# A change to a kernel

A Trainium2 kernel in raw Bass. Each change is traced through the code before it is run; then its result is given, and at the end why.

## The inputs

From the reference program:

~~~python
D_MODEL = 1024
BATCH = 1
SEQ = 512
DEPTH = 1
HEAD_DIM = 64
ROPE_THETA = 10000.0
EPS = 1e-6
NEG_INF = -1e30
DSW_WINDOWS = (128, 512, 2048)
DSW_DILATIONS = (1, 4, 16)
DSW_GROUPS = 3
DSW_HEADS_PER_GROUP = D_MODEL // 128
DSW_HEADS = DSW_GROUPS * DSW_HEADS_PER_GROUP
DSW_QKV_WIDTH = DSW_HEADS * HEAD_DIM
DSW_OUT_WIDTH = DSW_HEADS_PER_GROUP * HEAD_DIM
DIFF_HEADS = D_MODEL // (2 * HEAD_DIM)
DIFF_QK_WIDTH = DIFF_HEADS * 2 * HEAD_DIM
DIFF_V_WIDTH = DIFF_HEADS * 2 * HEAD_DIM
Q_BLOCK = 128
IN_WIDTHS = (DSW_QKV_WIDTH, DSW_QKV_WIDTH, DSW_QKV_WIDTH, DSW_OUT_WIDTH,
             DIFF_QK_WIDTH, DIFF_QK_WIDTH, DIFF_V_WIDTH, DIFF_V_WIDTH,
             2 * D_MODEL)
IN_WIDTH = sum(IN_WIDTHS)
kernel_name = "hybrid_dilated_diff_attention_block"
_drawn_inputs = setup_inputs
def setup_inputs(seed: int = 0) -> dict:
    key = jax.random.key(seed)
    ks = jax.random.split(key, 20)
    D = D_MODEL
    nrm = jax.random.normal
    x = nrm(ks[0], (BATCH, SEQ, D), jnp.float32)
    c = nrm(ks[1], (BATCH, D), jnp.float32)
    positions = (jnp.arange(SEQ, dtype=jnp.int32)[None, :]
                 + jax.random.randint(ks[2], (BATCH, 1), 0, 1024, dtype=jnp.int32))
    w_ada = nrm(ks[3], (DEPTH, D, 3 * D), jnp.float32) * (0.5 * D ** -0.5)
    b_ada = nrm(ks[4], (DEPTH, 3 * D), jnp.float32) * 0.02
    norm_pre = 1.0 + 0.01 * nrm(ks[5], (DEPTH, D), jnp.float32)
    w_in = nrm(ks[6], (DEPTH, D, IN_WIDTH), jnp.float32) * D ** -0.5
    lambda_q1 = nrm(ks[7], (DEPTH, HEAD_DIM), jnp.float32) * 0.1
    lambda_k1 = nrm(ks[8], (DEPTH, HEAD_DIM), jnp.float32) * 0.1
    lambda_q2 = nrm(ks[9], (DEPTH, HEAD_DIM), jnp.float32) * 0.1
    lambda_k2 = nrm(ks[10], (DEPTH, HEAD_DIM), jnp.float32) * 0.1
    diff_subln = 1.0 + 0.01 * nrm(ks[11], (DEPTH, 2 * HEAD_DIM), jnp.float32)
    w_proj_a = nrm(ks[12], (DEPTH, DSW_OUT_WIDTH, D), jnp.float32) * DSW_OUT_WIDTH ** -0.5
    w_proj_b = nrm(ks[13], (DEPTH, DIFF_V_WIDTH, D), jnp.float32) * DIFF_V_WIDTH ** -0.5
    w_out = nrm(ks[14], (DEPTH, D, D), jnp.float32) * D ** -0.5
    norm_post = 1.0 + 0.01 * nrm(ks[15], (DEPTH, D), jnp.float32)
    return {"x": x, "c": c, "positions": positions, "w_ada": w_ada, "b_ada": b_ada,
            "norm_pre": norm_pre, "w_in": w_in, "lambda_q1": lambda_q1, "lambda_k1": lambda_k1,
            "lambda_q2": lambda_q2, "lambda_k2": lambda_k2, "diff_subln": diff_subln,
            "w_proj_a": w_proj_a, "w_proj_b": w_proj_b, "w_out": w_out, "norm_post": norm_post}
def setup_inputs(seed=0):
    import zlib
    import numpy as np
    out = dict(_drawn_inputs(seed))
    spreads = {}
    factors = {'norm_pre': 8.0,
     'lambda_q1': 63.904,
     'lambda_k1': 64.0,
     'lambda_q2': 32.01,
     'lambda_k2': 49.104,
     'diff_subln': 64.0,
     'norm_post': 47.441}
    for name, (base, spread) in spreads.items():
        noise = np.random.default_rng([zlib.crc32(name.encode()), seed]).standard_normal(out[name].shape)
        drawn = base * np.exp(spread * noise) if base else spread * noise
        out[name] = __import__('jax').numpy.asarray(drawn.astype(out[name].dtype))
    for name, factor in factors.items():
        out[name] = (out[name] * factor).astype(out[name].dtype)
    return out
~~~

## The kernel

This version passes the check below. Parts that the changes do not touch are left out, as marked.

~~~python
from contextlib import ExitStack
import numpy as np
import concourse.bass as bass
from concourse import mybir
from concourse.alu_op_type import AluOpType as ALU
ACT = mybir.ActivationFunctionType
F32 = mybir.dt.float32
F32R = mybir.dt.float32r
BF16 = mybir.dt.bfloat16
I32 = mybir.dt.int32
AX_X = mybir.AxisListType.X
P = 128
D = 1024
S = 512
KT = D // P
NT = S // P
HD = 64
BW = 256
EPS = 1e-6
SCALE = HD ** -0.5
# ... lines 21 to 30 left out
N_WIN, N_DIFF = 6, 4
# ... lines 32 to 36 left out
        self.kind, self.which, self.weights, self.col, self.nk = kind, which, weights, col, nk
# ... lines 38 to 40 left out
        self.kind, self.which = block.kind, block.which
# ... lines 42 to 51 left out
def plan():
# ... lines 53 to 73 left out
    tiles, start_tick, tick = [], [], 0
# ... lines 75 to 82 left out
    tiles[1], tiles[2] = tiles[2], tiles[1]
    tiles[1].u, tiles[2].u = 1, 2
# ... lines 85 to 106 left out
    return blocks, tiles, start_tick, end, t0, steps
def build(nc, x, c, positions, w_ada, b_ada, norm_pre, w_in, lambda_q1, lambda_k1, lambda_q2,
          lambda_k2, diff_subln, w_proj_a, w_proj_b, w_out, norm_post, rope_rows, out):
    blocks, tiles, start_tick, END, T0, steps = plan()
    NB = len(blocks)
    def by_tick(items, at):
        found = {}
        for i in items:
            found.setdefault(at(i), []).append(i)
        return lambda t: found.get(t, [])
    tiles_done = by_tick(tiles, lambda t: t.last)
# ... lines 118 to 131 left out
    vt_at = by_tick([t for t in tiles if t.kind == "vt"], lambda t: free_turn(t.last + (1 if t.j else 2)))
# ... lines 133 to 148 left out
    prep_at = lambda t: prep.get(t, [])
# ... lines 150 to 163 left out
    for t in range(LAST_TICK + 1):
# ... lines 165 to 169 left out
            turned_no["ya", tt] = len(turned_no)
        for i in gate_row_at(t):
            turned_no["gate", i] = len(turned_no)
        for tile in vt_at(t):
# ... lines 174 to 179 stand in the diff
    vt_tiles = [t for t in tiles if t.kind == "vt"]
    tanh_no = ordinals(("zd", "za", "ga", "gb"))
    z_no = ordinals(("zd", "za"))
    g_no = ordinals(("ga", "gb"))
# ... lines 184 to 186 left out
    rope_at = by_tick([t for t in tiles if t.kind in "qk"], rope_tick)
    add_tick = lambda t: rope_tick(t) + (t.u >= 4)
    rope_add_at = by_tick([t for t in tiles if t.kind in "qk"], add_tick)
    rope_lo_at = by_tick([t for t in tiles if t.kind in "qk"], lambda t: add_tick(t) + 1)
    MIXED, n = {}, 0
    for t in tiles:
        if t.kind in "ab":
            MIXED[t.u] = n + 1
            n += 2 if t.kind == "b" else 1
    B_MIXED = {2 * t.which + t.j: MIXED[t.u] + 1 for t in tiles if t.kind == "b"}
    G_DONE = {(t.kind[1], t.which, t.j): g_no[t.u] + 1 for t in tiles if t.kind in ("ga", "gb")}
    Z_DONE = {2 * t.which + t.j: z_no[t.u] + 1 for t in tiles if t.kind == "zd"}
    DIFF_S0 = min(s.s for s in steps if s.group == 3)
    A_FIRST = min(t.b for t in tiles if t.kind == "a")
    B_FIRST = min(t.b for t in tiles if t.kind == "b")
    ROWS_AFTER, n = [], 0
    for stage in range(N_WIN):
# ... lines 204 to 207 left out
    for s in steps:
        COPIED_BEFORE[s.s] = n
        n += bool(s.copies)
    mults_of = {}
    for t in tiles:
        if t.kind in "qk":
            mults_of[t.which] = rope_no[t.u]
    v_of = {t.which: v_no[t.u] for t in tiles if t.kind == "v"}
    vt_of = {t.which: t.u for t in tiles if t.kind == "vt"}
    weights = {"in": w_in[0], "pa": w_proj_a[0], "pb": w_proj_b[0], "out": w_out[0]}
    scratch = nc.dram_tensor("window_rows", (N_WIN, S, OW), F32, kind="Internal").ap()
    trig_rows = nc.dram_tensor("trig_rows", (NT, HD // 2, 3, P), F32, kind="Internal").ap()
    with ExitStack() as ctx:
        def sb(name, shape, dt=F32, on=ctx):
            return on.enter_context(nc.sbuf_tensor(name, shape, dt))
        def sem(name):
            return ctx.enter_context(nc.semaphore(name))
        proj = ctx.enter_context(nc.psum_tensor("proj", [P, 4, S], F32))
# ... lines 226 to 228 left out
        def spare(name):
            scope = ExitStack()
            t = sb(name, [P, 4, BW], F32R, scope)
# ... lines 232 to 235 left out
        raw = sb("raw", [P, RAW, 4, BW])
        w_hi = sb("w_hi", [P, 2, KT, BW], F32R)
        w_lo = sb("w_lo", [P, 2, KT, BW], F32R)
        zd = sb("zd", [P, 8, S])
        scope = ExitStack()
        block2_hi = sb("block2_hi", [P, KT, BW], F32R, scope)
# ... lines 242 to 262 left out
        ada = [sb(f"ada_{ch}", [P, KT, 2, BW], on=begin) for ch in range(N_CH - 1)]
# ... lines 264 to 266 left out
        ada.append(sb("ada_last", [P, KT, 2, BW], on=second))
        first_raw = sb("first_raw", [P, RAW, 4, BW], on=second)
# ... lines 269 to 274 left out
        def stage_tensors(parity, on):
            return {
                "q": [sb(f"q_{w}{parity}", [P, 2, S], F32R, on) for w in ("hi", "lo")],
                "k": [sb(f"k_{w}{parity}", [P, 2, S], F32R, on) for w in ("hi", "lo")],
                "v": sb(f"v_{parity}", [P, NT, 2, BW], F32R, on),
# ... lines 280 to 288 left out
        cos_t = sb("cos_t", [P, S], on=early)
        sin_t = sb("sin_t", [P, S], on=early)
# ... lines 291 to 293 left out
        rope_o = sb("rope_o", [P, S], on=early)
# ... lines 295 to 300 left out
        rows_in = sb("rows_in", [P, N_WIN, OW], on=early)
        merged = sb("merged", [P, S], on=early)
        mstat = sb("mstat", [P, 12, 32], on=early)
        mix_in = sb("mix_in", [P, NT, N_WIN, 8], on=early)
# ... lines 305 to 313 left out
        stage_mem = lambda n: odd if n % 2 else even
# ... lines 315 to 332 left out
        out_stored = [sem(f"out_stored{i}") for i in range(2)]
        const_done = sem("const_done")
        pool_chain = sem("pool_chain")
        h_lo_done = sem("h_lo_done")
        h_lo_pool = sem("h_lo_pool")
# ... lines 338 to 344 stand in the diff
        yd_lo_done = sem("yd_lo_done")
        g_lo_done = sem("g_lo_done")
        act_tanh_c = sem("act_tanh_c")
        act_x_sq = sem("act_x_sq")
        act_sin = sem("act_sin")
# ... lines 350 to 355 left out
        rope_copied = sem("rope_copied")
        rope_hi_done = sem("rope_hi_done")
        v_hi_done = sem("v_hi_done")
# ... lines 359 to 374 left out
        lam_dots = sem("lam_dots")
        silu_done = sem("silu_done")
        first_cos_done = sem("first_cos_done")
        xt_dve = sem("xt_dve")
# ... lines 379 to 385 stand in the diff
        z_done = sem("z_done")
        gate_done = sem("gate_done")
        ab_mixed = sem("ab_mixed")
        max_done = sem("max_done")
# ... lines 390 to 406 left out
        pv_done = sem("pv_done")
# ... lines 408 to 413 left out
        def in_order(dst, tile):
            g = group_of(tile.which)
            if g in (1, 2):
                return [(dst.rearrange("p (c i) -> p i c", c=4),
                         lambda t: t.rearrange("p (i c) -> p i c", c=4))]
            pairs = orders(tile)
            if pairs is None:
                return [(dst, lambda t: t)]
            return [(dst[:, a:b], (lambda t, lo=lo, hi=hi: t[:, lo:hi])) for (a, b), (lo, hi) in pairs]
        def vt_parts(half, tile):
            return stage_mem(tile.which)["v"][:, :, half, tile.j * P:(tile.j + 1) * P]
        def w_place(half):
# ... lines 426 to 428 left out
            if b == 3:
                hi = odd["v"][:].rearrange("p t w e -> p (t w e)")
                lo = odd["k"][1 - h][:].rearrange("p j s -> p (j s)")
                return [w.rearrange("p (k n) -> p k n", k=4) for w in (hi[:, h * 4 * BW:(h + 1) * 4 * BW], lo)]
            if b <= NB:
                return [w[:, b % 2, 4 * h:4 * h + 4, :] for w in (w_hi, w_lo)]
            if b == NB + 1:
                flat = [w[:].rearrange("p m s -> p (m s)") for w in ya]
                return [w[:, h * 4 * BW:(h + 1) * 4 * BW].rearrange("p (k n) -> p k n", k=4) for w in flat]
            flat = [w[:].rearrange("p k s -> p (k s)") for w in (h_hi, h_lo)]
            at = (b - NB - 2) * KT * BW + h * 4 * BW
            return [w[:, at:at + 4 * BW].rearrange("p (k n) -> p k n", k=4) for w in flat]
        PASSES = ((0, 0), (0, 1), (1, 0))
        xt = zd
# ... lines 443 to 445 left out
        def piece_place(kk):
            at = 4 + 2 * (kk % 2)
            return zd[:, at:at + 2, :].rearrange("p a s -> p (a s)")
        def turn_place(k):
            return score[:, k, :] if k < 2 else proj[:, k - 2, :] if k < 6 else turned[:]
# ... lines 451 to 461 left out
                engine.wait_ge(h_lo_done, k + 1 if k < 2 else k - 1)
        def xt_wait(engine, k):
            if k in (4, 5):
                engine.wait_ge(xt_dve, k - 3)
            else:
                engine.wait_ge(xt_act, {6: 1, 2: 2, 7: 3, 3: 4}[k])
        def first_v(i):
            return score[:, i, :].rearrange("p (j e) -> p j e", j=2)
# ... lines 470 to 476 stand in the diff
        def cos_place(tile):
            n = rope_no[tile.u]
# ... lines 479 to 485 stand in the diff
                engine.wait_ge(first_swapped[n // 2], 64)
            else:
                engine.wait_ge(swapped[n % 4], 64 * (n // 4))
        def den0(s):
# ... lines 490 to 494 left out
        def _(sp):
            ada_rows = w_ada[0].rearrange("(a p) (r n) -> p a r n", p=P, r=3)
            def load_ada(ch, kk):
                sp.dma_start(ada[ch][:, kk, :, :], ada_rows[:, kk, 0:2, ch * BW:(ch + 1) * BW]).then_inc(ada_loaded[ch][kk], 16)
            def load_half(n):
# ... lines 500 to 502 left out
                name, col = (blocks[b].weights, blocks[b].col) if b < NB else ("out", (b - NB) * BW)
                src = weights[name].rearrange("(k p) n -> p k n", p=P)[:, 4 * h:4 * h + 4, col:col + BW]
# ... lines 505 to 531 left out
            for i in range(4):
                for table, a in ((cos_t, 2), (sin_t, i % 2)):
# ... lines 534 to 537 left out
            def swap_heads(tile):
                n = rope_no[tile.u]
                sp.wait_ge(rope_copied, n + 1)
                if n >= 6:
                    sp.wait_ge(rope_done, n - 1)
                at, other = rope_place(tile)
                for i in range(4):
                    j = i ^ 1
                    sp.dma_start(other[32 * i:32 * i + 32, :], at[32 * j:32 * j + 32, :]).then_inc(swapped[n % 4], 16)
            def store_rows(stage):
                sp.wait_ge(sums_copied, 4 * (stage + 1))
                dst = scratch[stage]
                if group_of(stage) == 0:
                    sp.dma_start(dst[HD:S - HD, :].rearrange("(t p) f -> p t f", p=P), rows_out[:, 1:NT, :]).then_inc(rows_stored, 16)
                    sp.dma_start(dst[S - HD:S, :], rows_out[0:HD, 0, :]).then_inc(rows_stored, 16)
                    sp.dma_start(dst[0:HD, :], rows_out[HD:P, 0, :]).then_inc(rows_stored, 16)
                else:
                    sp.dma_start(dst.rearrange("(i c) f -> i c f", c=4), rows_out[:]).then_inc(rows_stored, 16)
            next_half = len(prep_at(-1)) + RAW
            for n in range(6, next_half):
                if n == 9:
                    for pair in range(2):
                        sp.wait_ge(rope_copied, 2 * pair + 2)
                        for i in range(4):
                            j = i ^ 1
                            sp.dma_start(zd[32 * i:32 * i + 32, 4 + 2 * pair:6 + 2 * pair, :],
                                         zd[32 * j:32 * j + 32, 2 * pair:2 * pair + 2, :]).then_inc(first_swapped[pair], 16)
# ... lines 565 to 568 left out
                    if tile.kind in "qk":
# ... lines 570 to 604 left out
            for tt in range(NT):
                for n_h, i in enumerate((1, 0)):
                    sp.wait_ge(out_done, 2 * tt + n_h + 1)
                    sp.dma_start(out[0, tt * P:(tt + 1) * P, i * S:(i + 1) * S],
                                 zd[:, 2 * (2 + tt % 2) + i, :]).then_inc(out_stored[tt % 2], 16)
# ... lines 610 to 614 left out
        def _(pool):
# ... lines 616 to 635 left out
            for tt in range(NT):
                pool.wait_ge(act_x_sq, tt + 1)
                link(nc.gpsimd.tensor_scalar(st[:, 4 + tt:5 + tt], st[:, tt:tt + 1], 1.0 / D, EPS, ALU.mult, ALU.add))
                nc.gpsimd.tensor_tensor(st[:, 8 + tt:9 + tt], st[:, 4 + tt:5 + tt], half_c[:, 0:1], ALU.pow).then_inc(x_pow_done, 1)
            def angles():
                pool.wait_ge(pos_loaded, 16 * (NT + 1))
                ts_, tt_ = nc.gpsimd.tensor_scalar, nc.gpsimd.tensor_tensor
                link(nc.gpsimd.tensor_copy(angle, pos.bitcast(I32)))
                link(ts_(angle, angle, rope_c[:, 0:1], None, ALU.mult))
                link(ts_(turns, angle, float(1 / (2 * np.pi)), ROUND, ALU.mult, ALU.add))
                link(ts_(turns, turns, ROUND, None, ALU.subtract))
                for part in TWO_PI:
                    link(ts_(complement, turns, part, None, ALU.mult))
                    link(tt_(angle, angle, complement, ALU.subtract))
# ... lines 650 to 652 left out
                link(ts_(turns, turns, 1.0, None, ALU.add))
                link(tt_(complement, angle, turns, ALU.mult))
                ts_(complement, complement, -1.0, float(np.pi / 2), ALU.mult, ALU.add).then_inc(angle_done, 1)
# ... lines 656 to 663 left out
            def cut_slice(n, k):
                hi, lo = w_place(halves[n])
                nc.gpsimd.tensor_tensor(lo[:, k, :], raw_place(n)[:, k, :], hi.bitcast(F32)[:, k, :],
                                        ALU.subtract).then_inc(w_lo_done, 1)
# ... lines 668 to 677 left out
            for k in (2, 3):
                pool.wait_ge(h_hi_done, k + 1)
                pool.wait_ge(h_f_done, k + 1)
                nc.gpsimd.tensor_tensor(h_lo[:, k, :], h_f[:, k % 2, :], h_hi[:, k, :].bitcast(F32),
                                        ALU.subtract).then_inc(h_lo_pool, 1)
            for part in FIRST_LO[2:]:
                for n, k in part:
                    pool.wait_ge(w_hi_done, n + 1)
                    cut_slice(n, k)
            for half in prep_at(-1)[6:]:
                cut_lo(half)
# ... lines 689 to 696 stand in the diff
                for s in pv_at(t - 1):
                    if s.last and s.group == 3:
                        n = diff_ends.index(s)
                        y = lambda i: ystat[:, i, :]
# ... lines 701 to 710 left out
                        link(ptt(y(4), y(4), y(7), ALU.add))
                        link(ptt(y(6), y(6), y(2), ALU.mult))
                        link(ptt(y(6), y(6), y(8), ALU.subtract))
# ... lines 714 to 725 left out
                for tt in mix_at(t - 2):
# ... lines 727 to 730 left out
                    link(nc.gpsimd.tensor_tensor(sum_, part(0), part(1), ALU.add))
                    nc.gpsimd.tensor_tensor(sum_, sum_, part(2), ALU.add).then_inc(merged_done, 1)
                if t == ya_split_tick:
                    for m in range(NT):
                        pool.wait_ge(ya_hi_done, m + 1)
                        nc.gpsimd.tensor_tensor(ya[1][:, m, :], za[:, m, :], ya[0][:, m, :].bitcast(F32),
                                                ALU.subtract).then_inc(ya_lo_done, 1)
                for tile in tiles_done(t - 1):
                    if tile.kind == "b":
                        n = 2 * tile.which + tile.j
                        pool.wait_ge(g_hi_done, n + 1)
                        nc.gpsimd.tensor_tensor(g_lo[:, n, :], gates[:, tile.which % 2, tile.j, :],
                                                g_hi[:, n, :].bitcast(F32), ALU.subtract).then_inc(g_lo_done, 1)
            for tile in tiles_done(LAST_TICK):
                if tile.kind == "b":
                    n = 2 * tile.which + tile.j
                    pool.wait_ge(g_hi_done, n + 1)
                    nc.gpsimd.tensor_tensor(g_lo[:, n, :], gates[:, tile.which % 2, tile.j, :],
                                            g_hi[:, n, :].bitcast(F32), ALU.subtract).then_inc(g_lo_done, 1)
# ... lines 750 to 754 left out
        def _(act):
# ... lines 756 to 767 left out
            def cut_hi(half):
# ... lines 769 to 774 left out
                if 4 <= b <= NB:
                    before = max(t.u for t in tiles if t.b == (b - 2 if b != 4 else 0))
                    act.wait_ge(proj_done, before + 1)
                elif b > NB:
                    act.wait_ge(proj_done, max(t.u for t in tiles if t.kind == ("a" if b == NB + 1 else "gb")) + 1)
                nc.scalar.activation(w_place(half)[0], raw_place(n), ACT.Copy).then_inc(w_hi_done, 1)
            for tt in range(2, NT):
                act.wait_ge(x_pow_done, tt + 1)
                nc.scalar.activation(x_in[:, tt, :], x_in[:, tt, :], ACT.Copy,
                                     scale=st[:, 8 + tt:9 + tt]).then_inc(x_norm_act, 1)
            def keep_x(k):
                act.wait_ge(x_turned, k + 1)
                nc.scalar.activation(xt[:, k, :], turn_place(k), ACT.Copy).then_inc(xt_act, 1)
# ... lines 788 to 826 left out
            for k in (6, 7):
                h_round(k)
                h_full(k)
            def rope_copy(tile):
                n = rope_no[tile.u]
# ... lines 832 to 838 stand in the diff
                if tile.which >= 2:
                    act.wait_ge(pv_done, last_step[tile.which - 2] + 1)
                act.wait_ge(rope_done, n + 1)
# ... lines 842 to 848 stand in the diff
                if tile.kind in "ab":
                    return
                act.wait_ge(proj_done, tile.u + 1)
                if tile.kind == "vt":
                    n = vt_no[tile.u]
                    if n >= 2:
                        act.wait_ge(t_filled, turned_no["vt", vt_tiles[n - 2].u] + 1)
                    nc.scalar.activation(head_sums[:, tile.j, :].rearrange("p (c i) -> p c i", c=4),
                                         bank.rearrange("p (i c) -> p c i", c=4), ACT.Copy).then_inc(vt_copied, 1)
                elif tile.kind == "v":
                    if tile.which >= 2:
                        act.wait_ge(pv_done, last_step[tile.which - 2] + 1)
                    dst = stage_mem(tile.which)["v"]
                    if tile.which == 0:
# ... lines 863 to 869 stand in the diff
                    nc.scalar.activation(za[:, 2 * tile.which + tile.j, :], bank, ACT.Tanh, scale=0.5).then_inc(tanh_done, 1)
                else:
                    slot = gates[:, tile.which % 2, 2 * (tile.kind == "gb") + tile.j, :]
                    if tile.which < 2:
                        act.wait_ge(pv_done, last_step[STAGES - 2] + 1)
                        act.wait_ge(rope_lo_done, mults_of[STAGES - 1] + 1)
# ... lines 876 to 878 left out
                    nc.scalar.activation(slot, bank, ACT.Tanh, scale=0.5).then_inc(tanh_done, 1)
# ... lines 880 to 898 left out
            def turned_hi(s):
# ... lines 900 to 902 left out
                nc.scalar.activation(at_hi[:, s.s % 2, :], turned[:], ACT.Copy).then_inc(t_hi_done, 1)
            def vt_hi(tile):
# ... lines 905 to 907 left out
                nc.scalar.activation(vt_parts(0, tile), turned[:].rearrange("p (c e) -> p c e", c=4),
                                     ACT.Copy).then_inc(vt_hi_done, 1)
# ... lines 910 to 917 left out
            def cut_y(n):
                act.wait_ge(t_read, turned_no["y", diff_ends[n].hd] + 1)
                nc.scalar.activation(yd_at(0, n), zd[:, n, :], ACT.Copy).then_inc(yd_hi_done, 1)
            for pair in range(2):
                cut_hi(halves[6 + pair])
                for tile in tiles[2 * pair:2 * pair + 2]:
# ... lines 924 to 927 left out
            for t in range(8, LAST_TICK + 1):
# ... lines 929 to 946 left out
                if t == ya_split_tick:
                    act.wait_ge(pv_done, last_step[STAGES - 2] + 1)
                    act.wait_ge(t_read, turned_no["ya", NT - 1] + 1)
                    act.wait_ge(rope_lo_done, mults_of[STAGES - 1] + 1)
                    for m in range(NT):
                        nc.scalar.activation(ya[0][:, m, :], za[:, m, :], ACT.Copy).then_inc(ya_hi_done, 1)
# ... lines 953 to 960 left out
                for tile in tiles_done(t):
                    if tile.kind == "b":
# ... lines 963 to 967 left out
                        nc.scalar.activation(g_hi[:, n, :], gates[:, tile.which % 2, tile.j, :], ACT.Copy).then_inc(g_hi_done, 1)
# ... lines 969 to 977 left out
        def _(dve):
# ... lines 979 to 983 left out
            tt_ = nc.vector.tensor_tensor
            ts_ = nc.vector.tensor_scalar
            stt = nc.vector.scalar_tensor_tensor
# ... lines 987 to 991 left out
            tt_(silu_c[:, 1, :], silu_c[:, 0, :], cols[:, 0:KT], ALU.mult).then_inc(silu_done, 1)
# ... lines 993 to 997 left out
            def sum_ada(ch, kk):
# ... lines 999 to 1001 left out
                if kk == 0:
                    if ch == 0:
                        dve.wait_ge(silu_done, 1)
                    elif ch == 1:
# ... lines 1006 to 1009 left out
                else:
                    dve.wait_ge(ada_used, KT * ch + kk)
                    ins = stt(out=kept if kk == KT - 1 else total, in0=ada[ch][:, kk, :, :],
                              scalar=silu_c[:, 1, kk:kk + 1], in1=total, op0=ALU.mult, op1=ALU.add)
                ins.then_inc(ada_used, 1)
            def modulate(ch):
                ks = slice(2 * ch, 2 * ch + 2)
                at = lambda first: cols[:, first + 2 * ch:first + 2 * ch + 2]
                dve.wait_ge(mod_done, ch + 1)
                link(tt_(ab[:, 0, ks], sums[:, 4 * ch:4 * ch + 2], at(16), ALU.add))
                link(stt(out=ab[:, 0, ks], in0=ab[:, 0, ks], scalar=1.0, in1=at(32), op0=ALU.add, op1=ALU.mult))
                tt_(ab[:, 1, ks], sums[:, 4 * ch + 2:4 * ch + 4], at(8), ALU.add).then_inc(ab_done, 1)
            def h_rest(k):
                dve.wait_ge(h_hi_done, k + 1)
                dve.wait_ge(h_f_done, k + 1)
                tt_(h_lo[:, k, :], h_f[:, k % 2, :], h_hi[:, k, :].bitcast(F32), ALU.subtract).then_inc(h_lo_done, 1)
# ... lines 1026 to 1061 left out
            def lambda_dots():
                dve.wait_ge(small_loaded, 64)
                for i in range(2):
                    link(nc.vector.tensor_tensor_reduce(out=junk[:, 0:HD], in0=lam_in[:, 2 * i, :], in1=lam_in[:, 2 * i + 1, :],
                                                        scale=1.0, scalar=0.0, op0=ALU.mult, op1=ALU.add,
                                                        accum_out=lam[:, i:i + 1]))
                nc.vector.tensor_copy(lam[:, 6:7], lam[:, 0:1]).then_inc(lam_dots, 1)
            def lambda_end():
                dve.wait_ge(act_lam, 1)
                link(tt_(lam[:, 4:5], lam[:, 2:3], lam[:, 3:4], ALU.subtract))
                link(ts_(lam[:, 5:6], lam[:, 4:5], LAMBDA_INIT, -1.0, ALU.add, ALU.mult))
                link(ts_(cols[:, 41:42], cols[:, 40:41], 1.0 - LAMBDA_INIT, None, ALU.mult))
            def first_cos(tile):
                n = rope_no[tile.u]
                dve.wait_ge(proj_done, tile.u + 1)
# ... lines 1077 to 1099 stand in the diff
                    ins = tt_(dst, view(cos_place(tile)), view(other), ALU.add)
                ins.then_inc(rope_done, 1)
            def rope_cut(tile):
                n = rope_no[tile.u]
                dve.wait_ge(rope_hi_done, n + 1)
# ... lines 1105 to 1111 stand in the diff
                        v = stage_mem(0)["v"][:, tile.j - 1:tile.j + 1, :, :]
                        tt_(v[:, :, 1, :], first_v(tile.j // 2), v[:, :, 0, :].bitcast(F32), ALU.subtract).then_inc(v_lo_done, 2)
# ... lines 1114 to 1120 stand in the diff
                    link(ts_(slot, slot, 0.5, 0.5, ALU.mult, ALU.add))
                    tt_(slot, bank, slot, ALU.mult).then_inc(z_done, 1)
                elif tile.kind in ("ga", "gb"):
                    slot = gates[:, tile.which % 2, 2 * (tile.kind == "gb") + tile.j, :]
                    dve.wait_ge(tanh_done, tanh_no[tile.u] + 1)
                    ts_(slot, slot, 0.5, 0.5, ALU.mult, ALU.add).then_inc(gate_done, 1)
                elif tile.kind in "ab":
# ... lines 1128 to 1130 left out
                    tt_(slot, bank, slot, ALU.mult).then_inc(ab_mixed, 1)
                    if tile.kind == "b":
                        dve.wait_ge(ab_mixed, MIXED[tile.u])
                        first = gates[:, tile.which % 2, tile.j, :]
                        tt_(first, first, slot, ALU.add).then_inc(ab_mixed, 1)
            def out_lo(half):
# ... lines 1137 to 1139 left out
                tt_(lo, raw[:, n % RAW, :, :], hi.bitcast(F32), ALU.subtract).then_inc(out_lo_done, 1)
# ... lines 1141 to 1155 left out
            def join(s):
# ... lines 1157 to 1160 left out
                link(stt(out=d[:, 6:7], in0=den0(s), scalar=lam[:, 5:6], in1=d[:, 4:5], op0=ALU.mult, op1=ALU.mult))
                stt(out=p0, in0=p1, scalar=d[:, 6:7], in1=p0, op0=ALU.mult, op1=ALU.add).then_inc(joined, 1)
            def turned_lo(s):
# ... lines 1164 to 1166 left out
                tt_(at_lo[:, s.s % 2, :], turned[:], at_hi[:, s.s % 2, :].bitcast(F32),
                    ALU.subtract).then_inc(t_read, 1)
            def vt_lo(tile):
                dve.wait_ge(vt_hi_done, vt_no[tile.u] + 1)
                tt_(vt_parts(1, tile), turned[:].rearrange("p (c e) -> p c e", c=4), vt_parts(0, tile).bitcast(F32),
                    ALU.subtract).then_inc(t_read, 1)
            def copy_sums(s):
                dve.wait_ge(pv_done, s.s + 1)
                if s.group == 3:
# ... lines 1176 to 1178 left out
                    at = 2 * P * (s.part % 2)
                    nc.vector.tensor_reduce(head_sums[:, s.hd % 2, s.part * P:(s.part + 1) * P],
                                            sums[:, at:at + 2 * P].rearrange("p (w e) -> p e w", w=2),
                                            AX_X, ALU.add).then_inc(sums_copied, 1)
                elif s.group == 0:
                    nc.vector.tensor_reduce(rows_out[:, 2 * s.part:2 * s.part + 2, (s.head - 1) * HD:(s.head + 1) * HD],
                                            sums[:].rearrange("p (w t e) -> p t e w", w=2, t=2),
                                            AX_X, ALU.add).then_inc(sums_copied, 1)
                else:
                    nc.vector.tensor_reduce(rows_out[:, :, s.head * HD:(s.head + 1) * HD],
                                            sums[:].rearrange("p (t w e) -> p t e w", t=NT, w=2),
                                            AX_X, ALU.add).then_inc(sums_copied, 1)
# ... lines 1191 to 1229 left out
            def gate_merged(tt):
# ... lines 1231 to 1233 left out
                tt_(part, turned[:].rearrange("p (m s) -> p m s", m=NT), part, ALU.mult).then_inc(t_read, 1)
# ... lines 1235 to 1247 left out
            for t in range(8, LAST_TICK + 1):
# ... lines 1249 to 1268 left out
                for kk in piece_at(t):
# ... lines 1270 to 1273 left out
                    else:
                        dve.wait_ge(piece_added, kk)
                        stt(out=gate_row[:], in0=piece, scalar=silu_c[:, 1, kk:kk + 1], in1=gate_row[:],
                            op0=ALU.mult, op1=ALU.add).then_inc(piece_added, 1)
# ... lines 1278 to 1298 left out
                for i in gate_row_at(t):
# ... lines 1300 to 1303 left out
                    tt_(r[:, 0, :], turned[:], r[:, 0, :], ALU.add).then_inc(t_read, 1)
# ... lines 1305 to 1310 left out
                if t > ya_split_tick and n_y < 6:
                    dve.wait_ge(yd_hi_done, n_y + 1)
                    tt_(yd_at(1, n_y), zd[:, n_y, :], yd_at(0, n_y).bitcast(F32), ALU.subtract).then_inc(yd_lo_done, 1)
                    n_y += 1
                for s in y_at(t):
                    if diff_ends.index(s) == 7:
                        for n in (6, 7):
                            dve.wait_ge(yd_hi_done, n + 1)
                            tt_(yd_at(1, n), zd[:, n, :], yd_at(0, n).bitcast(F32), ALU.subtract).then_inc(yd_lo_done, 1)
            dve.wait_ge(yd_lo_done, 8)
            dve.wait_ge(gate_row_done, 1)
            for tt in range(NT):
                if tt >= 2:
                    dve.wait_ge(out_stored[tt % 2], 32)
                for n_h, i in enumerate((1, 0)):
                    dve.wait_ge(out_squares, 2 * tt + n_h + 1)
                    if n_h == 1:
                        link(tt_(st[:, 32 + tt:33 + tt], st[:, 24 + 2 * tt:25 + 2 * tt], st[:, 25 + 2 * tt:26 + 2 * tt], ALU.add))
                        ts_(st[:, 36 + tt:37 + tt], st[:, 32 + tt:33 + tt], 1.0 / D, EPS, ALU.mult, ALU.add).then_inc(out_mean, 1)
# ... lines 1330 to 1334 left out
                for i in (1, 0):
                    at = zd[:, 4 + 2 * (tt % 2) + i, :]
                    stt(out=at, in0=at, scalar=st[:, 40 + tt:41 + tt], in1=zd[:, 2 * (tt % 2) + i, :],
                        op0=ALU.mult, op1=ALU.add).then_inc(out_done, 1)
        @block.tensor
        def _(pe):
            mm = nc.tensor.matmul
            def scores(s):
# ... lines 1343 to 1347 left out
                if s.part == 0 and s.head == 0:
                    pe.wait_ge(rope_lo_done, mults_of[s.stage] + 1)
# ... lines 1350 to 1356 left out
            def twin_scores(s, twin):
                both = (s, twin)
                if s.s == 0:
                    pe.wait_ge(const_done, 2)
                    pe.wait_ge(mask_done, 1)
                    pe.wait_ge(v_lo_done, 4)
                else:
                    pe.wait_ge(exp_done, s.s)
                if s.part == 0:
                    pe.wait_ge(rope_lo_done, mults_of[s.stage] + 1 if s.stage or s.head else 2)
# ... lines 1367 to 1374 left out
                for i in range(n_q):
# ... lines 1376 to 1382 left out
                    for at, key, n_k in keys:
                        for n, (a, b) in enumerate(PASSES):
                            for one in both:
                                ins = mm(score[:, one.s % 2, i * w + at:i * w + at + n_k],
# ... lines 1387 to 1389 left out
                                if n == 2 and i == n_q - 1 and (at, key, n_k) == keys[-1]:
# ... lines 1391 to 1403 left out
            def pv(s):
                pe.wait_ge(t_read, turned_no["step", s.s] + 1)
                if s.head == 0 and s.part == 0:
                    if s.stage in v_of:
                        pe.wait_ge(v_lo_done, v_of[s.stage] + 1)
# ... lines 1409 to 1412 left out
                v = stage_mem(s.stage)["v"]
# ... lines 1414 to 1453 left out
            def gate_sum(i):
                turn_bank(("gate", i))
                pe.wait_ge(piece_added, KT)
                mm(turned[:], ones[:], gate_row[:, i * S:(i + 1) * S], start=True, stop=True).then_inc(t_filled, 1)
# ... lines 1458 to 1465 stand in the diff
                elif old.kind == "v":
                    pe.wait_ge(v_lo_done, v_no[old.u] + 1)
                elif old.kind == "vt":
                    pe.wait_ge(vt_copied, vt_no[old.u] + 1)
                elif old.kind in ("zd", "za"):
                    pe.wait_ge(z_done, z_no[old.u] + 1)
                elif old.kind in ("ga", "gb"):
                    pe.wait_ge(tanh_done, tanh_no[old.u] + 1)
                else:
                    pe.wait_ge(ab_mixed, MIXED[old.u])
            def products(tile, ks):
                nk = tile.block.nk
                for k in ks:
# ... lines 1479 to 1484 left out
                        pe.wait_ge(ya_lo_done, k + 1)
                    for n, (a, b) in enumerate(PASSES):
                        if tile.kind == "v":
                            dst = bank_of(tile)
# ... lines 1489 to 1495 stand in the diff
                            elif tile.kind == "b":
                                right = yd_at(b, k)
                            else:
                                right = (h_hi, h_lo)[b][:, k, :]
                        ins = mm(dst, left, right, start=k == 0 and n == 0, stop=k == nk - 1 and n == 2,
# ... lines 1501 to 1509 left out
            def modulation(ch):
# ... lines 1511 to 1515 left out
                for i, side in enumerate((1, 0)):
                    for k in range(2):
                        at = 4 * ch + 2 * i + k
                        ins = mm(sums[:, at:at + 1], ada[ch][:, 0, side, k * P:(k + 1) * P], ones[:, 0:1],
# ... lines 1520 to 1526 left out
            def first_products(some, k):
                for n, (a, b) in enumerate(((0, 0), (1, 0), (0, 1))):
                    for tile in some:
# ... lines 1530 to 1535 left out
                        elif n == 1:
# ... lines 1537 to 1541 left out
                        ins = mm(bank_of(tile), left, right, start=k == 0 and n == 0 and (tile.kind != "v" or tile.j % 2 == 0),
# ... lines 1543 to 1556 left out
            qk0, v0 = tiles[0:4], tiles[4:8]
# ... lines 1558 to 1598 left out
            def out_products(tt, b, ks):
                col = (b - NB) * BW
                dst = proj[:, 2 * (tt % 2):2 * (tt % 2) + 2, :].rearrange("p a s -> p (a s)")[:, col:col + BW]
# ... lines 1602 to 1612 left out
            for tt in range(NT):
                if tt < 2:
                    pe.wait_ge(ab_mixed, MIXED[len(tiles) - 4 + 2 * tt + 1])
# ... lines 1616 to 1644 left out
~~~

## The check

Each version is built for the chip and then run in the instruction-level simulator with its race detector on. The run must end, and the outputs must be finite and agree with the reference within bounds. A version can fail by a data race, a semaphore race, a deadlock, NaN or inf, wrong values, a read of memory that it has not written, or a refusal by the build. The simulator fills memory that was never written with NaN and refuses most reads of bytes that still belong to an earlier tile.

## Change 1, to the kernel above

~~~diff
--- before.py
+++ after.py
@@ -174,6 +174,15 @@
             turned_no["vt", tile.u] = len(turned_no)
     def ordinals(kinds):
         return {t.u: n for n, t in enumerate(x for x in tiles if x.kind in kinds)}
+    bank_no, bank_before, n = {}, {}, 0
+    for t in tiles:
+        shares = t.kind == "v" and t.which >= N_WIN and t.j % 2
+        n -= bool(shares)
+        bank_no[t.u] = n % 4
+        if not shares:
+            bank_before[t.u] = max([o.u for o in tiles if o.u < t.u and bank_no.get(o.u) == n % 4 and not (o.which == 0 and o.kind == "v")],
+                                   default=None)
+        n += 1
     rope_no = ordinals("qk")
     v_no = ordinals("v")
     vt_no = ordinals(("vt",))
@@ -338,7 +347,7 @@
         x_pow_done = sem("x_pow_done")
         w_lo_done = sem("w_lo_done")
         out_lo_done = sem("out_lo_done")
-        rope_cos_done = sem("rope_cos_done")
+        rope_pool_done = sem("rope_pool_done")
         pow_done = sem("pow_done")
         merged_done = sem("merged_done")
         ya_lo_done = sem("ya_lo_done")
@@ -379,7 +388,7 @@
         x_norm_done = sem("x_norm_done")
         ab_done = sem("ab_done")
         ada_used = sem("ada_used")
-        rope_sin_done = sem("rope_sin_done")
+        rope_dve_done = sem("rope_dve_done")
         rope_done = sem("rope_done")
         rope_lo_done = sem("rope_lo_done")
         v_lo_done = sem("v_lo_done")
@@ -470,7 +479,7 @@
         def bank_of(tile):
             if tile.kind == "v" and tile.which == 0:
                 return score[:, tile.j // 2, (tile.j % 2) * BW:(tile.j % 2 + 1) * BW]
-            return proj[:, tile.u % 4, 0:BW] if tile.kind == "v" else proj[:, tile.u % 4, :]
+            return proj[:, bank_no[tile.u], (tile.j % 2) * BW:(tile.j % 2 + 1) * BW] if tile.kind == "v" else proj[:, bank_no[tile.u], :]
         def rope_place(tile):
             n = rope_no[tile.u]
             return (zd[:, n, :], zd[:, 4 + n, :]) if n < 4 else (rope_x2[:, n % 2, :], rope_s2[:, n % 2, :])
@@ -479,7 +488,7 @@
             return first_cos_x[:, n, :] if n < 4 else rope_place(tile)[0]
         def rope_sum(tile):
             n = rope_no[tile.u]
-            return zd[:, n, :] if n < 4 else rope_o[:]
+            return zd[:, n, :] if n < 4 else bank_of(tile) if tile.which >= N_WIN else rope_o[:]
         def swapped_wait(engine, tile):
             n = rope_no[tile.u]
             if n < 4:
@@ -689,8 +698,11 @@
             for t in range(8, LAST_TICK + 1):
                 for tile in rope_at(t) if t >= 12 else []:
                     swapped_wait(pool, tile)
-                    at = rope_place(tile)[0]
-                    nc.gpsimd.tensor_tensor(at, at, cos_t[:], ALU.mult).then_inc(rope_cos_done, 1)
+                    at, other = rope_place(tile)
+                    if tile.which >= N_WIN:
+                        nc.gpsimd.tensor_tensor(other, other, sin_t[:], ALU.mult).then_inc(rope_pool_done, 1)
+                    else:
+                        nc.gpsimd.tensor_tensor(at, at, cos_t[:], ALU.mult).then_inc(rope_pool_done, 1)
                 for half in prep_at(t):
                     if half[0] < NB:
                         cut_lo(half)
@@ -832,7 +844,7 @@
                 act.wait_ge(proj_done, tile.u + 1)
                 if n >= 6:
                     act.wait_ge(rope_done, n - 1)
-                nc.scalar.activation(rope_place(tile)[0], proj[:, tile.u % 4, :], ACT.Copy,
+                nc.scalar.activation(rope_place(tile)[0], proj[:, bank_no[tile.u], :], ACT.Copy,
                                      scale=SCALE if tile.kind == "q" else 1.0).then_inc(rope_copied, 1)
             def rope_cut(tile):
                 n = rope_no[tile.u]
@@ -842,7 +854,7 @@
                 dst = stage_mem(tile.which)[tile.kind][0]
                 nc.scalar.activation(dst[:, tile.j, :], rope_sum(tile), ACT.Copy).then_inc(rope_hi_done, 1)
             def leave_bank(tile):
-                bank = proj[:, tile.u % 4, :]
+                bank = proj[:, bank_no[tile.u], :]
                 if tile.kind in "qk":
                     rope_copy(tile)
                     return
@@ -863,7 +875,7 @@
                         if tile.j % 2:
                             nc.scalar.activation(dst[:, tile.j - 1:tile.j + 1, 0, :], first_v(tile.j // 2), ACT.Copy).then_inc(v_hi_done, 2)
                     else:
-                        nc.scalar.activation(dst[:, tile.j, 0, :], bank[:, 0:BW], ACT.Copy).then_inc(v_hi_done, 1)
+                        nc.scalar.activation(dst[:, tile.j, 0, :], bank_of(tile), ACT.Copy).then_inc(v_hi_done, 1)
                 elif tile.kind == "zd":
                     nc.scalar.activation(zd[:, 2 * tile.which + tile.j, :], bank, ACT.Tanh, scale=0.5).then_inc(tanh_done, 1)
                 elif tile.kind == "za":
@@ -1077,23 +1089,32 @@
                 dve.wait_ge(rope_copied, n + 1)
                 if n == 0:
                     dve.wait_ge(trig_loaded, 128)
-                stt(out=cos_place(tile), in0=proj[:, tile.u % 4, :], scalar=SCALE if tile.kind == "q" else 1.0, in1=cos_t[:],
+                stt(out=cos_place(tile), in0=proj[:, bank_no[tile.u], :], scalar=SCALE if tile.kind == "q" else 1.0, in1=cos_t[:],
                     op0=ALU.mult, op1=ALU.mult).then_inc(first_cos_done, 1)
             def rope_turn(tile):
                 n = rope_no[tile.u]
+                if tile.which >= N_WIN:
+                    dve.wait_ge(rope_copied, n + 1)
+                    bank = bank_of(tile)
+                    stt(out=bank, in0=bank, scalar=SCALE if tile.kind == "q" else 1.0, in1=cos_t[:],
+                        op0=ALU.mult, op1=ALU.mult).then_inc(rope_dve_done, 1)
+                    return
                 swapped_wait(dve, tile)
                 if n == 0:
                     dve.wait_ge(trig_loaded, 128)
                 at, other = rope_place(tile)
-                tt_(other, other, sin_t[:], ALU.mult).then_inc(rope_sin_done, 1)
+                tt_(other, other, sin_t[:], ALU.mult).then_inc(rope_dve_done, 1)
             def rope_add(tile):
                 n = rope_no[tile.u]
                 at, other = rope_place(tile)
-                dve.wait_ge(rope_sin_done, n + 1)
+                dve.wait_ge(rope_dve_done, n + 1)
                 if n < 4:
                     dve.wait_ge(first_cos_done, n + 1)
                 else:
-                    dve.wait_ge(rope_cos_done, n - 3)
+                    dve.wait_ge(rope_pool_done, n - 3)
+                if tile.which >= N_WIN:
+                    tt_(rope_sum(tile), bank_of(tile), other, ALU.add).then_inc(rope_done, 1)
+                    return
                 if n > 4:
                     dve.wait_ge(rope_lo_done, n)
                 for dst, view in in_order(rope_sum(tile), tile):
@@ -1105,7 +1126,7 @@
                 hi, lo = stage_mem(tile.which)[tile.kind]
                 tt_(lo[:, tile.j, :], rope_sum(tile), hi[:, tile.j, :].bitcast(F32), ALU.subtract).then_inc(rope_lo_done, 1)
             def leave_bank(tile):
-                bank = proj[:, tile.u % 4, :]
+                bank = proj[:, bank_no[tile.u], :]
                 if tile.kind == "v" and tile.which == 0:
                     if tile.j % 2:
                         dve.wait_ge(v_hi_done, v_no[tile.u] + 1)
@@ -1114,7 +1135,7 @@
                 elif tile.kind == "v":
                     dve.wait_ge(v_hi_done, v_no[tile.u] + 1)
                     v = stage_mem(tile.which)["v"]
-                    tt_(v[:, tile.j, 1, :], bank[:, 0:BW], v[:, tile.j, 0, :].bitcast(F32), ALU.subtract).then_inc(v_lo_done, 1)
+                    tt_(v[:, tile.j, 1, :], bank_of(tile), v[:, tile.j, 0, :].bitcast(F32), ALU.subtract).then_inc(v_lo_done, 1)
                 elif tile.kind in ("zd", "za"):
                     slot = (zd if tile.kind == "zd" else za)[:, 2 * tile.which + tile.j, :]
                     dve.wait_ge(tanh_done, tanh_no[tile.u] + 1)
@@ -1458,8 +1479,12 @@
             def bank_free(u):
                 if u < 8:
                     return
-                old = tiles[u - (8 if u < 12 else 4)]
-                if old.kind in "qk":
+                if u not in bank_before:
+                    return
+                old = tiles[bank_before[u]]
+                if old.kind in "qk" and old.which >= N_WIN:
+                    pe.wait_ge(rope_lo_done, rope_no[old.u] + 1)
+                elif old.kind in "qk":
                     pe.wait_ge(rope_copied, rope_no[old.u] + 1)
                     if old.u < 4:
                         pe.wait_ge(first_cos_done, rope_no[old.u] + 1)
@@ -1489,7 +1514,7 @@
                             left = (h_hi, h_lo)[a][:, k, tile.j * P:(tile.j + 1) * P]
                             right = w[b][:, k % 4, :]
                         else:
-                            dst = proj[:, tile.u % 4, :]
+                            dst = proj[:, bank_no[tile.u], :]
                             left = w[a][:, k % 4, tile.j * P:(tile.j + 1) * P]
                             if tile.kind == "a":
                                 right = ya[b][:, k, :]
~~~

### Trace

1. The diff, hunk by hunk.
 - `bank_no`, `bank_before`: a Python table from tile number to PSUM bank of `proj` (4 banks of 2 KiB), and to the tile that held that bank before. An odd `v` tile with `which >= N_WIN` (6) shares its predecessor's bank.
 - `rope_cos_done` becomes `rope_pool_done`; `rope_sin_done` becomes `rope_dve_done`.
 - `bank_of`: `v` tiles take columns `(j % 2) * 256` of bank `bank_no`; others take the whole bank.
 - `rope_sum`: for `which >= N_WIN` and n >= 4 the sum lies in the PSUM bank.
 - Pool: for late tiles multiplies `other` by `sin_t`, otherwise `at` by `cos_t`.
 - ScalarE `rope_copy`, `leave_bank`: bank index; the `v` copy reads `bank_of(tile)`.
 - VectorE `first_cos`, `rope_turn`, `rope_add`, `leave_bank`: late tiles do the cosine product in the bank, then the add into the bank.
 - PE `bank_free`: waits on `bank_before`; a late q/k tile is freed by `rope_lo_done`.
 - PE `products`: destination bank `bank_no`.

2. The table loop. `n` starts at 0; tiles 0 to 3 take banks 0 to 3, tiles 4 to 7 (v of stage 0, `which == 0`, hence not shared) take 0 to 3 nominally although `bank_of` places them in `score`. For tile 8, `bank_before` is the max `o.u < 8` with bank 0 that is not a stage-0 v: tile 0. The old code gave `8 - 8 = 0`. Tile 12: bank 0, candidates 0, 4 (excluded), 8, giving 8, as before with `12 - 4`. These agree.

3. A shared tile. Suppose an even v tile has n = k before it: `bank_no = k % 4`, then n = k+1. The odd one subtracts 1, takes `k % 4`, skips `bank_before`, then n = k+1. The pair uses one bank. `bank_before` for a later tile of the same bank is the max u, so the odd tile of the pair. Its wait is `v_lo_done >= v_no[odd] + 1`; VectorE cuts v in order, so the even tile is finished too. This needs the two v tiles to be adjacent in `tiles`; the tile list is built in left-out lines, and if j runs 0, 1, 2, 3 with adjacent u's the sharing is right. `u not in bank_before` returns early for the odd tile.

4. Does the odd tile's matmul clear the even tile's bits? The matmul in `products` reads `start=k == 0 and n == 0`, with no condition on `j % 2`. `first_products` has such a condition: `(tile.kind != "v" or tile.j % 2 == 0)`. The Trainium skill's PSUM page says `first_mm` clears the bits of the whole 2 KiB bank over the quadrants written, not the data. If the even tile's accumulation is finished before the odd tile's first matmul, its data stand and nothing more is added to it. `products(tile, ks)` takes one tile and a range of ks, so the interleaving of two tiles is decided by the caller, left out. With `for k in ks` per tile and tiles issued in u order, the groups run one after another, and the odd group's clear does no harm.

5. PSUM bank conflict within a shared bank. Question: does PE write columns 256:512 for the odd v tile while ScalarE reads columns 0:256 in `nc.scalar.activation(dst[:, tile.j, 0, :], bank_of(tile), ACT.Copy)`, and VectorE in `tt_(v[:, tile.j, 1, :], bank_of(tile), ...)`? The even tile's ScalarE read starts at `act.wait_ge(proj_done, tile.u + 1)`, which the even tile's last matmul raises. PE then starts the odd tile. In `bank_free(u)` for the odd tile: `if u not in bank_before: return`. No wait on `v_hi_done` or `v_lo_done` of the even tile.

6. Could another line order them? `leave_bank` on ScalarE is called by tick for tiles done in that tick; the even tile's evacuation waits only for its own `proj_done`. The printed waits of `pe` inside `products` concern weights and `ya_lo_done`; other waits in lines 1479 to 1484 are left out. PE's queue also holds `scores`, `pv` with `t_read`, which bear on other engines' progress; none of their waits names `v_hi_done`, and `pv` at `s.head == 0` and `s.part == 0` waits on `v_lo_done` for the whole stage. So the odd tile's 24 matmuls (8 k, 3 passes) run with the even tile's copy in flight: ScalarE's 256-element read, then VectorE's. The skill's PSUM page says two engines on one bank and quadrant at once raise `PSUM_COLLISION` whether or not the columns are disjoint.

7. Test that against the passing code's own habits. Stage-0 v tiles share `score` banks in pairs, and there the copy is made only at `if tile.j % 2`, for both halves at once: `dst[:, tile.j - 1:tile.j + 1, 0, :]` with `v_hi_done` raised by 2. That path avoids exactly this overlap. The new late v path copies each half on its own, at its own `proj_done`. The difference is real, and only left-out ticks could keep the two apart; ticks are not semaphores.

8. Late q/k: `rope_turn` on VectorE waits `rope_copied >= n + 1`, so ScalarE's read of the bank is over before the in-place `stt`. One PSUM tensor input (`bank`), `cos_t` in SBUF, fp32 output: legal. `rope_add` waits `rope_dve_done >= n + 1` and `rope_pool_done >= n - 3`; the counts rise once per tile in either branch, and Pool begins at tile n = 4. It reads `bank_of` and `other`, writes the bank. Pool touches only `other` and `sin_t`, both SBUF.

9. `rope_add` skips `rope_lo_done >= n` for late tiles because `rope_o` is not used. ScalarE `rope_cut` reads the bank after `rope_done >= n + 1`; VectorE's `rope_cut` waits `rope_hi_done >= n + 1`, then reads. `bank_free` then waits `rope_lo_done >= rope_no + 1`. Those accesses form a chain. `in_order` is skipped: group 3 tiles with plain order are implied, `group_of(s >= 6)` being 3 through `s.group == 3` for diff stages; `orders` is left out.

10. Deadlock: a late q/k bank is held until `rope_lo_done`, one or two ticks later than `rope_copied`. PE's `bank_free(u)` may block while ScalarE or VectorE need PE's later work; the chain copy, swap, Pool product, add, cut needs `pv_done >= last_step[which - 2] + 1` in ScalarE's `rope_cut`. Those pv steps stand on PE's queue; whether they come before the blocked matmul depends on the left-out schedule. Step reuse of `rope_x2[n % 2]` is still guarded by `rope_done >= n - 1`, and the swap's wait is likewise the same. No printed line shows a cycle.

11. Weighing. The rope accesses in PSUM close on `rope_copied`, `rope_dve_done`, `rope_done`, `rope_hi_done` and `rope_lo_done`. The shared v bank does not close: the odd tile's matmuls follow the even tile's in PE order with no wait, while ScalarE and VectorE read the even half of the same bank. The forecast is a PSUM bank conflict reported as a race; a deadlock through longer bank holding is a lesser possibility, and a pass remains possible if left-out waits hold the odd tile back.

Verdict before the run: it fails with a data race (chance of passing: 35 in 100).

### Result

The version failed with a data race.

~~~text
PsumBankConflict: PSUM bank conflict (core 0): Activation READ(proj) and the earlier PE WRITE(proj) both use PSUM bank 0, partitions 0-31, and nothing orders them: the earlier instruction is PE instruction #2070 and engine Activation is only synchronized with PE instructions through #2050.
Prior Instruction I-7384 :  PE Matmult out=[dt.float32@proj_set+256:[[2048, 128], [1, 256]]] in=[dt.float32r@w_lo_set+1536:[[4096, 128], [1, 256]], dt.float32r@h_hi_set+3200:[[4096, 128], [1, 128]]] start_tensor_calc=False stop_tensor_calc=False tile_size=(128, 128) tile_position=(0, 0) 
Current Instruction I-2312 : ACT Activation wait:S[pv_done]>=28 out=[dt.float32r@v_0_set:[[2048, 128], [1, 256]]] in=[dt.float32@proj_set:[[2048, 128], [1, 256]], 0, 1, 0] func=ActivationFunctionType.Copy  update:S[v_hi_done]++1
~~~

## Trying a fix

Step 5 names it: PE #2070 is the odd tile (k = 6, j = 1, columns from 256), while ScalarE copies the even half, ordered only through #2050. Copying and cutting both halves after the odd tile, as stage 0 does, needs no new PE wait.

~~~diff
--- before.py
+++ after.py
@@ -876,5 +876,9 @@
                             nc.scalar.activation(dst[:, tile.j - 1:tile.j + 1, 0, :], first_v(tile.j // 2), ACT.Copy).then_inc(v_hi_done, 2)
                     else:
-                        nc.scalar.activation(dst[:, tile.j, 0, :], bank_of(tile), ACT.Copy).then_inc(v_hi_done, 1)
+                        if tile.which < N_WIN:
+                            nc.scalar.activation(dst[:, tile.j, 0, :], bank_of(tile), ACT.Copy).then_inc(v_hi_done, 1)
+                        elif tile.j % 2:
+                            nc.scalar.activation(dst[:, tile.j - 1:tile.j + 1, 0, :], bank.rearrange("p (j e) -> p j e", j=2),
+                                                 ACT.Copy).then_inc(v_hi_done, 2)
                 elif tile.kind == "zd":
                     nc.scalar.activation(zd[:, 2 * tile.which + tile.j, :], bank, ACT.Tanh, scale=0.5).then_inc(tanh_done, 1)
@@ -1133,4 +1137,10 @@
                         v = stage_mem(0)["v"][:, tile.j - 1:tile.j + 1, :, :]
                         tt_(v[:, :, 1, :], first_v(tile.j // 2), v[:, :, 0, :].bitcast(F32), ALU.subtract).then_inc(v_lo_done, 2)
+                elif tile.kind == "v" and tile.which >= N_WIN:
+                    if tile.j % 2:
+                        dve.wait_ge(v_hi_done, v_no[tile.u] + 1)
+                        v = stage_mem(tile.which)["v"][:, tile.j - 1:tile.j + 1, :, :]
+                        tt_(v[:, :, 1, :], bank.rearrange("p (j e) -> p j e", j=2), v[:, :, 0, :].bitcast(F32),
+                            ALU.subtract).then_inc(v_lo_done, 2)
                 elif tile.kind == "v":
                     dve.wait_ge(v_hi_done, v_no[tile.u] + 1)
~~~

Both reads of a shared bank now follow the odd tile's proj_done, and the next user waits for v_lo_done of that odd tile. Increments of 2 keep every later count. The odd group's start clears only bits, so the finished even half stands. The remaining risk is a second fault in the late rope path, such as a cycle from banks held until rope_lo_done; its printed waits close, so a pass is likelier than not. Chance of passing: 77 in 100.

The patched version passed the check.

The run confirms that with both halves copied and cut at the odd tile no conflict, deadlock or wrong value remains in the simulator; the patched version was not run on a chip. The patch cures the fault and keeps the shared bank. It gives up copying the even half while the odd tile's matmuls run. The ScalarE and VectorE hunks were tested only together.

## Why change 1 failed

The deciding rule, from the Trainium skill's PSUM page and the message, is that two engines on one bank and quadrant must be ordered even at disjoint columns. Before the change `tile.u % 4` gave the two v tiles different banks. The skill page says such an overlap raises `PSUM_COLLISION` and mostly gives the reader wrong data. Neither version was run on a chip, so an overlap in time there is not shown.

The trace in hindsight. The forecast was right. Steps 5 and 6 decided it, and step 7 rightly set against the new path the stage-0 path, whose form the repair takes over.

Step 6 is false where it says "printed waits of `pe` inside `products` concern weights and `ya_lo_done`". Only `ya_lo_done` is printed there, and any weight wait is in left-out lines. Step 6 is also false where it says that the even tile's evacuation "waits only for its own `proj_done`", and steps 5 and 7 name no other wait. A printed wait on `pv_done` stands before the late copy as well, but it does not order the odd tile's matmuls.

Step 10's "one or two ticks later" is a guess, since `rope_tick` is left out. Steps 3, 4 and 9 lean on left-out tile order, callers and grouping. Step 4's reading that the odd group's clear does no harm fits the pass, since the patched version leaves that `start` as it was. The doubt about deadlock is settled for the simulator: the patched version keeps the rope lines unchanged.

To carry over. When two output tiles come to share a PSUM bank, check that no other engine reads or writes the first half until the second half's matmuls are complete, or that those matmuls wait for that access, because ordering is needed per bank and quadrant and not per column.
